# A change to a kernel

A Trainium2 kernel in Tile. Each change is traced through the code before it is run; then its result is given, and at the end why.

## The inputs

From the reference program:

~~~python
D_MODEL = 1024
BATCH = 1
SEQ = 256
DEPTH = 2
DEC_BATCH = 1
DEC_SEQ = 512
PAST_LEN = 128
EPS = 1e-6
NEG_INF = -1e30
Q_BLOCK = 128
CONV_CH = 256
CONV_WIDTH = 31
SGU_CH = 256
SGU_GROUPS = 4
SGU_CHUNK = 128
MLA_HEADS = 4
MLA_Q_RANK = 256
MLA_KV_RANK = 128
MLA_NOPE = 64
MLA_ROPE = 32
MLA_V = 64
MLA_THETA = 10000.0
DIL_GROUPS = ((128, 1), (512, 4), (2048, 16))
N_DIL = 3
DIL_HEADS = 4
DIL_HEAD_DIM = 64
ROPE_THETA = 500000.0
ROPE_DIMS = DIL_HEAD_DIM // 4
N_BRANCH = 4
D_FF = 2816
FFN_CONV_WIDTH = 3
N_A = 2 * CONV_CH
N_B = 2 * SGU_CH
N_C = MLA_Q_RANK + MLA_KV_RANK + MLA_ROPE
N_D = 3 * N_DIL * DIL_HEADS * DIL_HEAD_DIM
N_G = N_BRANCH * D_MODEL
N_IN = N_A + N_B + N_C + N_D + N_G
IN_SPLITS = (N_A, N_A + N_B, N_A + N_B + N_C, N_A + N_B + N_C + N_D)
kernel_name = 'hybrid_gated_encoder'
~~~

The reference program's inputs, by name, type and shape:

~~~text
x_prompt: float32 [1, 256, 1024]
x_sample: float32 [1, 512, 1024]
attn_norm: float32 [2, 1024]
w_in: float32 [2, 1024, 7840]
conv_w: float32 [2, 31, 256]
conv_b: float32 [2, 256]
conv_ln_g: float32 [2, 256]
conv_ln_b: float32 [2, 256]
conv_w_o: float32 [2, 256, 1024]
sgu_ln_g: float32 [2, 256]
sgu_ln_b: float32 [2, 256]
sgu_w_s: float32 [2, 4, 128, 128]
sgu_b_s: float32 [2, 4, 128]
sgu_w_o: float32 [2, 256, 1024]
mla_g_cq: float32 [2, 256]
mla_g_ckv: float32 [2, 128]
mla_w_uq: float32 [2, 256, 384]
mla_w_ukv: float32 [2, 128, 512]
mla_g_qn: float32 [2, 96]
mla_g_kn: float32 [2, 96]
mla_w_o: float32 [2, 256, 1024]
dil_g_qn: float32 [2, 64]
dil_g_kn: float32 [2, 64]
dil_w_o: float32 [2, 256, 1024]
w_out: float32 [2, 1024, 1024]
ffn_norm: float32 [2, 1024]
ffn_w_up: float32 [2, 1024, 5632]
ffn_conv_w: float32 [2, 3, 5632]
ffn_conv_b: float32 [2, 5632]
ffn_w_down: float32 [2, 2816, 1024]
~~~

## The kernel

This version passes the check below. Parts that the changes do not touch are left out, as marked.

~~~python
import math
from contextlib import ExitStack, contextmanager
import numpy as np
import concourse.bass as bass
import concourse.tile as tile
from concourse import mybir
F32 = mybir.dt.float32
F32R = mybir.dt.float32r
I32 = mybir.dt.int32
AF = mybir.ActivationFunctionType
ALU = mybir.AluOpType
AX = mybir.AxisListType
DEPTH = 2
EPS = 1e-6
BIG = 1e30
NS, NP = 512, 256
NT = NS + NP
SEQS = ((0, 4), (4, 2))
GATE_ORDER = (2, 1, 3, 0)
NFF = 22
FF_PLAIN = 2
# ... lines 22 to 28 stand in the diff
def _table(dst, items):
    o = 0
    for name, n in items:
        dst[name] = (o, n)
        o += n
    return o
N_MC = _table(MC, (("conv_w", 62), ("conv_b", 2), ("cln_g", 2), ("cln_b", 2), ("sgu_b", 4), ("gcq", 2), ("gckv", 1), ("mrow", 64), ("drow", 32), ("mcol", 2), ("dcol", 2)))
N_FC = _table(FC, (("an", 8), ("fn", 8), ("fw", 132), ("fb", 44)))
N_HC = _table(HC, (("ident", 128), ("qs", 1), ("m0", 256), ("m2s", 128), ("m1p", 128), ("m2p", 128),
                   ("dc0", 48), ("ds0", 48), ("dc1", 48), ("ds1", 48), ("mc", 96), ("ms", 96)))
N_HK = N_HC - 384
def fm_units(w):
    K, M = w.shape
    a = w.reshape(K // 512, 4, 128, M // 128, 128).transpose(3, 0, 2, 1, 4)
    return a.reshape(M // 128, K // 512, 128, 512)
def layer_units(i, l):
    w_in = i["w_in"][l]
    out = []
    def tok(w):
        for k in range(w.shape[0] // 128):
            out.append(w[128 * k:128 * k + 128])
    def pair(w):
        K, M = w.shape
# ... lines 52 to 63 left out
    for b in GATE_ORDER:
        fg = fm_units(w_in[:, 3744 + 1024 * b:3744 + 1024 * b + 1024])
        fo = wo[b].reshape(2, 128, 4, 2, 128).transpose(2, 1, 3, 0, 4).reshape(4, 128, 512)
        for m in range(8):
            out.extend(fg[m])
            if m % 2 == 0:
                out.append(fo[m // 2])
# ... lines 71 to 75 left out
    for step in FF_SEQ:
        j0 = step[1]
        if step[0] == "u":
            out.extend(fu[j0])
            out.extend(fu[NFF + j0])
        else:
            n = step[2]
            w = wd[128 * j0:128 * (j0 + n)]
# ... lines 84 to 91 left out
def host_consts():
# ... lines 93 to 108 left out
    for nm, pos in (("0", nat), ("1", dil)):
        a, b = rope_np(pos.reshape(-1), 16, 500000.0)
        put("dc" + nm, a.reshape(128, 48))
        put("ds" + nm, b.reshape(128, 48))
# ... lines 113 to 117 left out
def layer_consts(i, l):
# ... lines 119 to 123 left out
    def col(a):
        return a.reshape(-1, 128).T
    put(c, MC, "conv_w", i["conv_w"][l].T.reshape(2, 128, 31).transpose(1, 0, 2))
    put(c, MC, "conv_b", col(i["conv_b"][l]))
    put(c, MC, "cln_g", col(i["conv_ln_g"][l]))
    put(c, MC, "cln_b", col(i["conv_ln_b"][l]))
    put(c, MC, "sgu_b", i["sgu_b_s"][l].T)
    put(c, MC, "gcq", col(i["mla_g_cq"][l]))
    put(c, MC, "gckv", col(i["mla_g_ckv"][l]))
# ... lines 133 to 141 left out
    put(f, FC, "an", col(i["attn_norm"][l]))
    put(f, FC, "fn", col(i["ffn_norm"][l]))
    put(f, FC, "fw", i["ffn_conv_w"][l].T.reshape(44, 128, 3).transpose(1, 0, 2))
    put(f, FC, "fb", col(i["ffn_conv_b"][l]))
# ... lines 146 to 150 left out
class Feed:
    def __init__(self, out, a, b=None, name=None, eng=None, done=(), last=0):
        self.out, self.a, self.b, self.name, self.eng = out, a, b, name, eng
        self.done, self.last = done, last
def layer_feeds(l, widths):
    n = len(widths)
    n_ff = sum(4 if x[0] == "u" else 2 * x[2] for x in FF_SEQ)
    out, late = [], []
    pool, dve = (lambda nc: nc.gpsimd), (lambda nc: nc.vector)
    def plain(u):
        return Feed("raw", u, done=(u,), last=u)
    u = l * n
    out += [plain(u + i) for i in range(n - n_ff)]
    u += n - n_ff
# ... lines 165 to 173 stand in the diff
        s1, s2, s4 = (f"s{x}_{u}" for x in (1, 2, 4))
        out += [Feed("raw", a11, last=a11), Feed("raw", a12, last=a12)] + late
        out += [
            Feed("sum", a21, a22, s1, pool, last=a22),
            Feed("sum", s1, a11, s2, dve, done=(s1,), last=a22),
            Feed("sum", s2, a12, s4, pool, done=(s2, s4, a12), last=a22),
            Feed("in", a21, a11, None, dve, done=(a21, a11), last=a22),
        ]
        late = [plain(a22)]
        u += 4
    assert u == l * n + n and not late
    return out
class Units:
    def __init__(self, net, n, w):
        self.net, self.n, self.w, self.have = net, n, w, []
    def __len__(self):
        return self.n * (512 // self.w)
    def __getitem__(self, k):
        per = 512 // self.w
        while len(self.have) <= k // per:
            self.have.append(self.net.unit())
        hi, lo = self.have[k // per]
# ... lines 196 to 204 stand in the diff
    NB = 24
    def __init__(self, ctx, tc, depth, widths, xin, wu, mcd, fcd, mud, hcd, out):
        self.tc, self.nc, self.depth, self.widths = tc, tc.nc, depth, widths
        self.xin, self.wu, self.mcd, self.fcd, self.mud, self.out = xin, wu, mcd, fcd, mud, out
        self.hcd = hcd
        def pool(name, **kw):
            return ctx.enter_context(tc.tile_pool(name=name, bufs=1, **kw))
        self.pc = pool("const")
        self.pw = pool("w")
        self.ph = pool("h")
        self.pd = pool("dram", space=bass.MemoryType.DRAM)
        self.n = 0
        self.now = 0.0
        self.fast, self.slow = [], []
        self.di = self.live = 0
        self.feeds = [f for l in range(depth) for f in layer_feeds(l, widths)]
        self.fs = self.fh = self.fl = 0
        self.raws, self.sums, self.ready = {}, {}, []
        self.t_raw, self.t_src, self.t_hi, self.src, self.hi = {}, {}, {}, {}, {}
# ... lines 224 to 234 left out
    def phase(self, name, ns, nmm):
        with self.tc.tile_pool(name=name, bufs=1) as self.pm, \
                self.tc.tile_pool(name=name + "ps", bufs=1, space=bass.MemoryType.PSUM) as self.pps:
            self.ns, self.nmm = ns, nmm
            yield
    def nm(self, s):
        self.n += 1
        return f"{s}_{self.n}"
    def mm_ps(self):
        return self.pps.tile([128, 1024], F32, tag="mm", name=self.nm("mm"), bufs=self.nmm)
    def ps(self, shape=(128, 512)):
        return self.pps.tile(list(shape), F32, tag="ps", name=self.nm("ps"), bufs=8 - 2 * self.nmm)
    def st(self, n):
        return self.pc.tile([128, n], F32, tag=f"st{(n + 7) // 8}", name=self.nm("st"), bufs=8)
    def b(self, shape=(128, NT), dt=F32):
        return self.ph.tile(list(shape), dt, tag="b", name=self.nm("b"), bufs=self.NB)
    def s(self, n=512):
        return self.pm.tile([128, n], F32, tag="s", name=self.nm("s"), bufs=self.ns)
    def q(self, us):
        self.now += us
        self.pump()
        self.step(self.now)
    def step(self, t):
        for e in list(self.fast):
            while e[0] <= t:
                try:
                    e[0] = max(e[0], self.now - 2.0) + next(e[1])
                except StopIteration:
                    self.fast.remove(e)
                    break
        if self.slow and self.slow[0][0] <= t:
            e = self.slow[0]
            try:
                e[0] = max(e[0], self.now - 2.0) + next(e[1])
            except StopIteration:
                self.slow.pop(0)
                if self.slow:
                    self.slow[0][0] = self.now
    def go_fast(self, gen, delay=0.0):
        self.fast.append([self.now + delay, gen])
    def go(self, gen):
# ... lines 276 to 281 stand in the diff
            self.now = max(self.now, t)
            self.step(self.now)
    def pump(self):
        more = True
        while more:
            more = False
# ... lines 288 to 305 stand in the diff
            self.di += 1
    def can_sum(self):
# ... lines 308 to 314 stand in the diff
        f = self.feeds[self.fs]
        if f.out == "raw":
            self.src[self.fs] = self.raws[f.a]
            self.t_src[self.fs] = self.now
        else:
# ... lines 320 to 326 stand in the diff
            f.eng(self.nc).tensor_add(o, a, b)
            self.src[self.fs] = o
            self.t_src[self.fs] = self.now + self.T_SUM
        self.fs += 1
# ... lines 331 to 337 stand in the diff
        self.fh += 1
# ... lines 339 to 345 stand in the diff
            (self.sums if isinstance(k, str) else self.raws).pop(k)
        self.fl += 1
    def unit(self):
        while not self.ready:
            if self.fl < self.fh:
                self.put_lo()
            elif self.fh < self.fs:
                self.put_hi()
            else:
                self.load_raw()
                self.put_src()
        self.load_raw()
        return self.ready.pop(0)
    def units(self, n, w):
        return Units(self, n, w)
    def release(self):
        self.live -= 1
    def split(self, hi, lo, src, scale=1.0):
        nc = self.nc
        if isinstance(scale, float) and scale == 1.0:
            nc.scalar.copy(hi, src)
            nc.vector.tensor_sub(lo, src, hi.bitcast(F32))
        else:
            nc.scalar.activation(hi, src, AF.Identity, scale=scale)
            nc.vector.scalar_tensor_tensor(lo, src, scale, hi.bitcast(F32), op0=ALU.mult, op1=ALU.subtract)
    def fm(self, segs, wts, xs, rel=0, k0=0, more=False):
        nc = self.nc
        K = len(xs)
        us = 3 * sum(c1 - c0 for _, c0, c1 in segs) / 2400.0
        for k in range(K):
            wh, wl = wts[k0 + k]
            xh, xl = xs[k]
            for i, (w, x) in enumerate(((wh, xh), (wh, xl), (wl, xh))):
                for ap, c0, c1 in segs:
                    nc.tensor.matmul(ap, w, x[:, c0:c1], start=(k == 0 and i == 0 and not more),
                                     stop=(k == K - 1 and i == 2), skip_group_check=more)
            if rel and k % rel == rel - 1:
                self.release()
            self.q(us)
    def halves(self, p):
        return ((p[:, 0:HALF], 0, HALF), (p[:, 512:512 + HALF], HALF, NT))
    def full(self, p):
        return ((p[:, 0:NS], 0, NS), (p[:, NS:NT], NS, NT))
    def tr(self, out, x):
        self.nc.tensor.transpose(out, x, self.ident)
    def tm(self, outs, wts, rel=0):
        nc = self.nc
        n = outs[0][0].shape[-1]
        for k in range(8):
            hh, hl = self.hs[k]
            wh, wl = wts[k]
            for ap, cols in outs:
                for i, (x, w) in enumerate(((hh, wh), (hh, wl), (hl, wh))):
                    nc.tensor.matmul(ap, x[:, cols], w, start=(k == 0 and i == 0), stop=(k == 7 and i == 2))
            if rel and k % rel == rel - 1:
# ... lines 401 to 406 left out
    def norm_begin(self):
        t = self.pc.tile([128, NT], F32, tag="ssq", name=self.nm("ssq"))
        self.ssq = t
        self.rbc = t
        self.rt = {0: self.pc.tile([128, 8], F32, tag="rt0", name=self.nm("rt0"), bufs=2),
                   NS: self.pc.tile([128, 4], F32, tag="rt1", name=self.nm("rt1"), bufs=2)}
        self.xg = {0: [], NS: []}
        self.hs = [(self.ph.tile([128, NT], F32R, tag="hh", name=self.nm("hh"), bufs=8),
                    self.ph.tile([128, NT], F32R, tag="hl", name=self.nm("hl"), bufs=8)) for _ in range(8)]
    def x_gen(self, k, x, g, c0, c1):
        nc = self.nc
        hi, lo = (t[:, c0:c1] for t in self.hs[k])
        nc.scalar.activation(hi, x[:, c0:c1], AF.Identity, scale=g[:, k:k + 1])
# ... lines 420 to 425 left out
        nc.vector.scalar_tensor_tensor(lo, x[:, c0:c1], g[:, k:k + 1], hi.bitcast(F32), op0=ALU.mult,
# ... lines 427 to 429 left out
    def x_in(self, k, x, g, c0, c1):
        e = [self.now, self.x_gen(k, x, g, c0, c1)]
        self.xg[c0].append(e)
        e[0] += next(e[1])
        self.fast.append(e)
# ... lines 435 to 444 left out
    def sq_in(self, k, x, c0, c1):
        e = [self.now, self.sq_gen(k, x, c0, c1)]
        self.xg[c0].append(e)
        e[0] += next(e[1])
        self.fast.append(e)
    def hnorm_gen(self, c0, g):
        nc = self.nc
        self.x_done(c0)
        n = HALF // 128
        stp = self.ps()
# ... lines 455 to 458 left out
        nc.vector.tensor_scalar(ms, stp[:, 0:n], 1.0 / 1024, EPS, op0=ALU.mult, op1=ALU.add)
        del stp
        r = self.rsqrt(ms, n)
        yield 3.0
        dg = self.s(HALF)
        for t in range(n):
            nc.vector.tensor_scalar_mul(dg[:, 128 * t:128 * t + 128], self.ident, r[:, t:t + 1])
        yield 1.0
        bc = self.ps()
        nc.tensor.matmul(bc[:, 0:HALF], self.ones, dg, start=True, stop=True)
        del dg
        yield 0.7
        cols = slice(c0, c0 + HALF)
# ... lines 472 to 517 stand in the diff
            for dt in e[1]:
                if n is not None and e[2] >= n:
                    e[0] = self.now + dt
                    return
            self.fast = [x for x in self.fast if x is not e]
    def x_done(self, c0):
        for e in self.xg[c0]:
            self.run_out(e)
        self.xg[c0] = []
    def norm_gen(self, c0, dil, after, e):
        nc = self.nc
        n = 4 if c0 == 0 else 2
        self.x_done(c0)
        cols = [slice(c0 + 128 * t, c0 + 128 * t + 128) for t in range(n)]
        if dil:
            cols += [slice(c0 + t, c0 + 128 * n, n) for t in range(n)]
        stp = self.ps()
        for i, c in enumerate(cols):
            nc.tensor.matmul(stp[:, i:i + 1], self.ssq[:, c], self.ones[:, 0:1], start=True, stop=True)
        w = len(cols)
        ms = self.st(w)
        nc.vector.tensor_scalar(ms, stp[:, 0:w], 1.0 / 1024, EPS, op0=ALU.mult, op1=ALU.add)
# ... lines 540 to 547 left out
        bc = self.ps()
        nc.tensor.matmul(bc[:, 0:128 * n], self.ones, dg, start=True, stop=True)
        yield 0.5
        nc.scalar.copy(self.rbc[:, c0:c0 + 128 * n], bc[:, 0:128 * n])
    def norm(self, c0, dil, delay, after=5.5):
        e = [self.now + delay, None, 0]
        e[1] = self.norm_gen(c0, dil, after, e)
        self.nrm[c0] = e
        self.fast.append(e)
    def finish(self, c0, n=None):
        e = self.nrm.get(c0)
        if e and not (n is not None and e[2] >= n):
            self.run_out(e, n)
    def r_of(self, g, t):
        r, n, i = (self.rt[0], 4, t) if t < 4 else (self.rt[NS], 2, t - 4)
# ... lines 563 to 566 left out
    def to_bin(self, b, src, t, scale=1.0):
        nc = self.nc
        p = self.ps([128, 2, 128])
        for f in range(2):
            self.tr(p[:, f, :], src[:, 128 * f:128 * f + 128])
        for f in range(2):
            self.split(b[f][0][:, 128 * t:128 * t + 128], b[f][1][:, 128 * t:128 * t + 128], p[:, f, :], scale)
    def rope_tables(self, dst, cos, sin, row, n, sc):
# ... lines 575 to 577 left out
        for i, tb in enumerate((cos, sin)):
# ... lines 579 to 582 left out
    def rope(self, eng, r, tab, t, nt, n):
        nc = self.nc
        shp = [128, 2 * nt, 4, 2 * n]
        w = self.pm.tile(shp, F32, tag="rt", name=self.nm("rt"), bufs=1)
# ... lines 587 to 592 left out
    def pipe(self, jobs, w):
        n = len(jobs)
        for i in range(n + 2):
            for group in (((0, 0), (6, 2)), ((1, 0), (3, 1)), ((2, 0), (4, 1), (5, 2))):
                for f, back in group:
                    j = i - back - int(f == 6)
                    if 0 <= j < n:
                        jobs[j][f]()
                yield w / 3.0
        for j in (n - 1,):
            jobs[j][6]()
    def mla_proj(self):
        nc = self.nc
        us = self.units(8, 416)
# ... lines 607 to 609 left out
        for ts in ((0, 1, 2, 3), (4, 5)) if self.l == 0 else ((0, 1), (2, 3), (4, 5)):
            c0 = NS * int(ts[0] == 4)
            self.x_done(c0)
            if self.l == 0 and c0:
                ps = [self.ps() for _ in ts]
            else:
                ps = [p[:, o:o + 512] for p in [self.mm_ps() for _ in ts[::2]] for o in (0, 512)]
            self.tm([(p[:, 0:416], slice(128 * t, 128 * t + 128)) for t, p in zip(ts, ps)], us, rel=int(ts[-1] == 5))
            self.finish(c0, 1)
            for t, p in zip(ts, ps):
                c = self.b((128, 416))
                nc.scalar.activation(c, p[:, 0:416], AF.Identity, scale=self.r_of(0, t))
                self.cz.append(c)
                self.go_fast(self.mla_sums(t, c), 4.0 + 1.5 * (t - ts[0]))
# ... lines 624 to 630 left out
    def mla(self):
# ... lines 632 to 661 left out
        held = []
        for t in range(8):
# ... lines 664 to 671 left out
            cols = slice(128 * t, 128 * t + 128)
# ... lines 673 to 713 left out
        jobs = []
# ... lines 715 to 719 left out
    def mla_job(self, t0, n, t, hh, qkT, v, b, sh):
# ... lines 721 to 741 left out
        def copy():
            e["PT"] = PT = self.s(S)
            pt = e.pop("pt")
            if hh % 2:
                nc.scalar.copy(PT, pt[:, 0:S])
            else:
                nc.vector.tensor_copy(PT, pt[:, 0:S])
# ... lines 749 to 775 left out
    def dil_proj(self, g):
        nc = self.nc
        us = self.units(8, 512)
        qT = [self.b() for _ in range(2)]
        kT = [self.b() for _ in range(2)]
        for t in range(0, 6, 2):
# ... lines 782 to 784 left out
            zs = [p[:, 0:512], p[:, 512:1024]]
# ... lines 786 to 795 left out
        us = self.units(4, 256)
# ... lines 797 to 816 left out
    def dil_norm(self, g, t, ds, ss, qT, kT):
# ... lines 818 to 830 left out
        for x in range(2):
# ... lines 832 to 834 left out
            cols = slice(128 * (t + x), 128 * (t + x) + 128)
# ... lines 836 to 839 left out
    def dil_attn(self, g, qT, kT, v):
# ... lines 841 to 860 left out
        jobs = []
# ... lines 862 to 868 left out
    def dil_job(self, g, si, t0, n, i0, nt, par, qT, kT, v, vs, sh):
        nc = self.nc
        if g == 0:
            lo, hi = max(0, 128 * i0 - 64), min(128 * n, 128 * i0 + 192)
# ... lines 873 to 916 left out
        def copy():
            pt = e.pop("pt")
            e["PT"] = PT = self.s().rearrange("p (a q) -> p a q", a=4)
            if W == 192:
                for z, (a, c, _) in enumerate(blocks):
                    nc.vector.tensor_copy(PT[0:c - a, 2 * z:2 * z + 2, :], pt[0:c - a, 2 * z:2 * z + 2, :])
            else:
                nc.vector.tensor_copy(PT, pt)
# ... lines 925 to 950 left out
    def dil_merge(self):
# ... lines 952 to 954 left out
        def load(t):
            mg, stt = self.b((128, 3, 256)), self.st(24)
            src = self.do[:, 128 * t:128 * t + 128, :].rearrange("g p c -> p g c")
            nc.sync.dma_start(out=mg, in_=src[:, :, 0:256])
            nc.sync.dma_start(out=stt.rearrange("p (g c) -> p g c", g=3), in_=src[:, :, 256:264])
            return mg, stt.rearrange("p (g c) -> p g c", g=3)
# ... lines 961 to 1010 left out
    def conv_post(self, hc):
# ... lines 1012 to 1056 left out
        for t0, n in SEQS:
            S = 128 * n
            cols = slice(128 * t0, 128 * (t0 + n))
# ... lines 1060 to 1072 left out
    def sgu(self):
        us = self.units(8, 512)
# ... lines 1075 to 1078 left out
        for t in range(0, 6, 2):
            p = self.mm_ps()
            self.tm([(p[:, 512 * x:512 * x + 512], slice(128 * (t + x), 128 * (t + x) + 128)) for x in range(2)], us,
                    rel=int(t == 4))
# ... lines 1083 to 1086 left out
    def sgu_tile(self, t, p, u, v):
# ... lines 1088 to 1094 left out
        nc.vector.tensor_scalar(q, q, 0.044715, 1.0, op0=ALU.mult, op1=ALU.add)
# ... lines 1096 to 1100 left out
        nc.vector.scalar_tensor_tensor(v, q[:, 256:512], 1.0, v, op0=ALU.add, op1=ALU.mult)
        nc.vector.scalar_tensor_tensor(u, q[:, 0:256], 1.0, u, op0=ALU.add, op1=ALU.mult)
# ... lines 1103 to 1111 left out
    def sgu_mix(self, t, U, V, b):
        nc = self.nc
        for i, f in enumerate((nc.gpsimd.tensor_mul, nc.gpsimd.tensor_add)):
            f(V, V, self.sln[:, 256 * i:256 * i + 256].unsqueeze(1).broadcast_to([128, 2, 256]))
        yield 4.0
        po = self.ps([128, 2, 256])
        for g in range(4):
            c = slice(64 * g, 64 * g + 64)
# ... lines 1120 to 1129 left out
    def gating(self, bi, first, last):
        nc = self.nc
        b = self.bins[bi]
        for m in range(8):
            p = self.mm_ps()
            self.fm(self.full(p), self.units(2, 128), self.hs, rel=4)
            if m % 2 == 0:
                wo = self.units(1, 128)
            t = self.b()
            nc.vector.tensor_mul(t, p[:, 0:NT], self.rbc)
            nc.scalar.activation(t, t, AF.Tanh, scale=0.5)
            ys = self.ps(), self.ps((128, 256))
            segs = ((ys[0], 0, NS), (ys[1], NS, NT))
            self.fm(segs, wo, b, rel=2 * (m % 2), k0=2 * (m % 2))
            for y, c0, c1 in segs:
                nc.vector.scalar_tensor_tensor(t[:, c0:c1], t[:, c0:c1], 1.0, y, op0=ALU.add, op1=ALU.mult)
            if first:
                self.acc.append(t)
                continue
            a = self.acc[m]
            nc.gpsimd.tensor_add(a, a, t)
            if last:
                hi, lo = self.b(dt=F32R), self.b(dt=F32R)
                self.mg.append((hi, lo))
                self.go_fast(self.late_split(hi, lo, a), 2.0)
                self.acc[m] = None
        self.bins[bi] = None
    def late_split(self, hi, lo, a):
        nc = self.nc
        nc.scalar.activation(hi, a, AF.Identity, scale=0.5)
        yield 1.2
        nc.vector.scalar_tensor_tensor(lo, a, 0.5, hi.bitcast(F32), op0=ALU.mult, op1=ALU.subtract)
        yield 0.0
    def x_update(self, ps, x, m, g, c0, c1):
        self.nc.vector.tensor_add(x[:, c0:c1], x[:, c0:c1], ps)
        for a, b in ((0, NS), (NS, NT)):
            if c0 <= a and b <= c1:
                self.x_in(m, x, g, a, b)
    LAG = 4
    def add_x(self, p, x, m):
        self.nc.vector.tensor_add(x.rearrange("p (a c) -> p a c", a=2), x.rearrange("p (a c) -> p a c", a=2),
                                  p.rearrange("p (a c) -> p a c", a=2)[:, :, 0:HALF])
    def save_x(self, m, x, c0, c1):
        self.nc.sync.dma_start(out=self.xsp[m, :, c0:c1], in_=x[:, c0:c1])
        yield 0.0
    def proj_out(self):
        nc = self.nc
        self.xs = []
        self.norm_begin()
        self.xg = {0: [], HALF: []}
        src = self.xin if self.l == 0 else self.xsp
        for m in range(8):
            x = self.b()
            nc.sync.dma_start(out=x, in_=src[m])
            self.xs.append(x)
        for m in range(8 - self.LAG):
            p = self.mm_ps()
            self.fm(self.halves(p), self.units(2, 128), self.mg, rel=4)
            self.add_x(p, self.xs[m], m)
            self.sq_in(m, self.xs[m], 0, HALF)
            self.sq_in(m, self.xs[m], HALF, NT)
            self.go_fast(self.save_x(m, self.xs[m], 0, NT), 2.0)
        jobs = [(m, self.units(2, 128)) for m in range(8 - self.LAG, 8)]
        for c0 in (0, HALF):
            for i, (m, us) in enumerate(jobs):
                if i % 2 == 0:
                    p = self.mm_ps()
                pp = p[:, 512 * (i % 2):512 * (i % 2) + HALF]
                self.fm(((pp, c0, c0 + HALF),), us, self.mg, 4 if c0 else 0)
                x = self.xs[m][:, c0:c0 + HALF]
                nc.vector.tensor_add(x, x, pp)
                self.sq_in(m, self.xs[m], c0, c0 + HALF)
# ... lines 1202 to 1224 stand in the diff
    def ffn_conv(self, u, z, col, c0, c1):
        nc = self.nc
        w = self.f("fw")
        n = c1 - c0
        nc.vector.scalar_tensor_tensor(u[:, c0 + 1:c1], z[:, 0:n - 1], w[:, 3 * col:3 * col + 1], u[:, c0 + 1:c1],
                                       op0=ALU.mult, op1=ALU.add)
        nc.vector.scalar_tensor_tensor(u[:, c0:c1 - 1], z[:, 1:n], w[:, 3 * col + 2:3 * col + 3], u[:, c0:c1 - 1],
                                       op0=ALU.mult, op1=ALU.add)
# ... lines 1233 to 1246 stand in the diff
        cols = [c + j for j in range(FF_PLAIN) for c in (0, NFF)]
# ... lines 1248 to 1279 stand in the diff
        one = lambda x: [tuple(t[:, x] for t in h) for h in self.hs]
        b11, b21, b22 = one(a)[0:4], one(a)[4:8], one(b)[4:8]
        p = self.mm_ps()
        X, Y = p[:, 0:HALF], p[:, 512:512 + HALF]
        z1, z2 = self.s(NT), self.s(NT)
        def prod(ap, xs, more=False):
            self.fm(((ap, 0, HALF),), self.units(1, 128), xs, 4, more=more)
        prod(X, b11)
        nc.scalar.copy(z1[:, a], X)
        prod(Y, b21)
        nc.vector.tensor_add(z1[:, a], z1[:, a], Y)
        self.ffn_rest()
        Z = self.mm_ps()[:, 0:HALF]
        prod(Z, self.tx["T1"])
        nc.scalar.activation(z2[:, b], Z, AF.Identity, scale=-1.0)
        prod(X, self.tx["T2"], True)
        nc.scalar.copy(z1[:, b], X)
# ... lines 1297 to 1306 stand in the diff
            return
        j, X, z2, u1 = self.rest
# ... lines 1309 to 1321 stand in the diff
        nc.gpsimd.tensor_mul(t, t, b)
        yield 3.0
        nc.scalar.activation(hi, t, AF.Identity, scale=0.5)
        yield 1.2
        nc.vector.scalar_tensor_tensor(lo, t, 0.5, hi.bitcast(F32), op0=ALU.mult, op1=ALU.subtract)
        yield 0.0
    def ffn(self):
        nc = self.nc
# ... lines 1330 to 1385 stand in the diff
        fct = self.pc.tile([128, N_FC], F32, tag="fc", name=self.nm("fc"), bufs=2)
        self.nc.sync.dma_start(out=fct, in_=self.fcd[l])
        return fct
    def run(self):
        nc, tc = self.nc, self.tc
        self.xsp = self.pd.tile([8, 128, NT], F32, tag="xsp", name="xsp", bufs=1)
        self.hc = self.pc.tile([128, N_HK], F32, tag="hc", name="hc")
        self.ident = self.h("ident")
        self.ones = self.pc.tile([128, 128], F32, tag="ones", name="ones")
        self.mhalf = self.pc.tile([128, 16], F32, tag="mhalf", name="mhalf")
        nc.vector.memset(self.ones, 1.0)
        nc.vector.memset(self.mhalf, -0.5)
        with self.phase("first", 4, 2):
            self.fct = self.load_fc(0)
            self.norm_begin()
            xs = [self.b() for _ in range(8)]
            ds = [(xs[k][:, c0:c1], self.xin[k, :, c0:c1]) for c0, c1 in ((0, NS), (NS, NT)) for k in range(8)]
            ds.insert(8, (self.hc[:, 0:128], self.hcd[:, 0:128]))
            ds = iter(ds)
            def load():
                d = next(ds, None)
                if d:
                    nc.sync.dma_start(out=d[0], in_=d[1])
            load()
            for k in range(5):
                self.load_raw(k + 1)
                load()
            load()
            for c0, c1 in ((0, NS), (NS, NT)):
                for k in range(8):
                    if c0 == 0:
# ... lines 1417 to 1419 left out
                        self.load_raw(3)
                        load()
                        load()
                    self.x_in(k, xs[k], self.f("an"), c0, c1)
# ... lines 1424 to 1426 left out
        for l in range(self.depth):
            self.l = l
            nfct = self.load_fc(l + 1) if l + 1 < self.depth else None
# ... lines 1430 to 1433 left out
            with self.phase(f"ffn{l}", 6, 3):
                if nfct is not None:
# ... lines 1436 to 1439 left out
    def mixer(self):
        nc, pm = self.nc, self.pm
        self.mct = pm.tile([128, N_MC], F32, tag="mc", name=self.nm("mc"))
        nc.sync.dma_start(out=self.mct, in_=self.mcd[self.l])
        self.do = self.pd.tile([3, NT, 264], F32, tag="do", name=self.nm("do"), bufs=2)
        self.rc = self.b((128, 384))
        nc.sync.dma_start(out=self.rc, in_=self.hcd[:, N_HK:N_HC])
        self.dtab = pm.tile([128, 2, 2, 6, 2, 16], F32, tag="dtab", name=self.nm("dtab"))
# ... lines 1448 to 1451 left out
        self.go_fast(self.dil_tables(), 14.0)
        hc = self.conv_proj()
        ed = ec
        for g in range(3):
            t = self.dil_proj(g)
            self.drain(ed)
# ... lines 1458 to 1460 left out
        del hc, t
# ... lines 1462 to 1465 left out
        self.drain(em)
        self.gating(3, False, False)
        self.drain(ea)
        self.gating(0, False, True)
        self.drain()
def build(tc, depth, widths, xin, wu, mcd, fcd, mud, hcd, out):
    with ExitStack() as ctx:
        net = Net(ctx, tc, depth, widths, xin, wu, mcd, fcd, mud, hcd, out)
        with tc.manual_schedule():
            net.run()
def pack(inputs, depth=DEPTH):
    i = {k: np.asarray(v) for k, v in inputs.items()}
    x = np.concatenate([i["x_sample"][0], i["x_prompt"][0]], axis=0)
    xin = np.ascontiguousarray(x.T).reshape(8, 128, NT)
    us = [layer_units(i, l) for l in range(depth)]
    wu = np.zeros((depth, len(us[0]), 128, 512), np.float32)
    for l in range(depth):
        for n, u in enumerate(us[l]):
            wu[l, n, :, :u.shape[1]] = u
    cs = [layer_consts(i, l) for l in range(depth)]
    return [u.shape[1] for u in us[0]], {
# ... lines 1487 to 1493 left out
def kernel(**inputs):
    import concourse.bacc as _bacc
    from concourse.bass_utils import run_bass_kernel_spmd as _run
    nc = _bacc.Bacc("TRN2", target_bir_lowering=False, num_devices=1)
    widths, arrays = pack(inputs)
    args = [nc.dram_tensor(n, a.shape, F32, kind="ExternalInput").ap() for n, a in arrays.items()]
    out = nc.dram_tensor("out", (8, 128, NT), F32, kind="ExternalOutput").ap()
# ... lines 1501 to 1505 left out
~~~

## The check

Each version is built for the chip and then run in the instruction-level simulator with its race detector on. The run must end, and the outputs must be finite and agree with the reference within bounds. A version can fail by a data race, a semaphore race, a deadlock, NaN or inf, wrong values, a read of memory that it has not written, or a refusal by the build. The simulator fills memory that was never written with NaN and refuses most reads of bytes that still belong to an earlier tile. Tile gives a tile its slot at its first write; tiles of one tag take their slots in the order in which the code first writes them, while other ready work may be reordered; a deadlock over slots is found when the kernel is built.

## Change 1, to the kernel above

~~~diff
--- before.py
+++ after.py
@@ -22,7 +22,8 @@
 HALF = NT // 2
 FF_SEQ = (("u", 0), ("u", 1), ("u", 2), ("u", 3), ("d", 0, 2), ("u", 4), ("u", 5), ("u", 6), ("d", 2, 4), ("u", 7),
           ("u", 8), ("u", 9), ("u", 10), ("d", 6, 4), ("u", 11), ("u", 12), ("u", 13), ("u", 14), ("d", 10, 4),
-          ("u", 15), ("u", 16), ("u", 17), ("u", 18), ("u", 19), ("d", 14, 4), ("u", 20), ("u", 21), ("d", 18, 4))
+          ("u", 15), ("u", 16), ("u", 17), ("u", 18), ("u", 19), ("d", 14, 2), ("u", 20), ("u", 21), ("d", 16, 2),
+          ("d", 18, 4))
 MC = {}
 FC = {}
 HC = {}
@@ -165,9 +166,9 @@
     for step in FF_SEQ:
         if step[0] == "d" or step[1] < FF_PLAIN:
             c = 2 * step[2] if step[0] == "d" else 4
-            out += late
+            new = [plain(u + i) for i in range(c)]
+            out += new[:1] + late + new[1:]
             late = []
-            out += [plain(u + i) for i in range(c)]
             u += c
             continue
         a11, a12, a21, a22 = range(u, u + 4)
@@ -196,9 +197,10 @@
         o = self.w * (k % per)
         return hi[:, o:o + self.w], lo[:, o:o + self.w]
 class Net:
-    WB = 8
-    RB = 6
+    WB = 9
+    RB = 9
     SB = 3
+    NW = 25
     T_HI = 3.0
     T_SUM = 1.8
     T_LO = 0.7
@@ -276,6 +278,9 @@
         e = [self.now, gen]
         self.slow.append(e)
         return e
+    def drain_one(self):
+        self.now = max(self.now, min(x[0] for x in self.fast))
+        self.step(self.now)
     def drain(self, e=None):
         while (e in self.slow) if e is not None else (self.slow or self.fast):
             t = min([x[0] for x in self.fast] + [x[0] for x in self.slow[:1]])
@@ -288,18 +293,22 @@
             if self.fl < self.fh and self.t_hi[self.fl] + self.T_LO <= self.now:
                 self.put_lo()
                 more = True
-            if self.fh < self.fs and self.live < self.WB and self.t_src[self.fh] <= self.now:
+            if self.fh < self.fs and self.live < self.WB and self.room(0, 1) and self.t_src[self.fh] <= self.now:
                 self.put_hi()
                 more = True
             if self.can_sum() and self.t_due() <= self.now:
                 self.put_src()
                 more = True
             self.load_raw()
-    def load_raw(self, most=None):
-        while self.di < self.depth * len(self.widths) and len(self.raws) < (self.RB if most is None else most):
+    def room(self, n, live=0):
+        return 2 * (self.live + live) + len(self.raws) + len(self.sums) + n <= self.NW
+    def w(self, n, name, dt=F32):
+        return self.pw.tile([128, n], dt, tag="w", name=self.nm(name), bufs=self.NW)
+    def load_raw(self, most=RB):
+        while self.di < self.depth * len(self.widths) and len(self.raws) < most and self.room(1, 1):
             l, i = divmod(self.di, len(self.widths))
             n = self.widths[i]
-            raw = self.pw.tile([128, n], F32, tag="raw", name=self.nm("raw"), bufs=self.RB)
+            raw = self.w(n, "raw")
             self.nc.sync.dma_start(out=raw, in_=self.wu[l, i, :, 0:n])
             self.raws[self.di] = raw
             self.t_raw[self.di] = self.now
@@ -308,7 +317,7 @@
         if self.fs >= len(self.feeds):
             return False
         f = self.feeds[self.fs]
-        return f.last < self.di and not (f.out == "sum" and len(self.sums) >= self.SB)
+        return f.last < self.di and not (f.out == "sum" and (len(self.sums) >= self.SB or not self.room(1)))
     def t_due(self):
         return self.t_raw[self.feeds[self.fs].last] + self.T_HI
     def put_src(self):
@@ -320,7 +329,7 @@
             a = self.sums[f.a] if isinstance(f.a, str) else self.raws[f.a]
             b = self.raws[f.b]
             if f.out == "sum":
-                o = self.pw.tile([128, 512], F32, tag="sum", name=self.nm("sum"), bufs=self.SB)
+                o = self.w(512, "sum")
                 self.sums[f.name] = o
             else:
                 o = a
@@ -331,7 +340,7 @@
     def put_hi(self):
         raw = self.src[self.fh]
         self.live += 1
-        hi = self.pw.tile(list(raw.shape), F32R, tag="whi", name=self.nm("whi"), bufs=self.WB)
+        hi = self.w(raw.shape[1], "whi", F32R)
         self.nc.scalar.copy(hi, raw)
         self.hi[self.fh] = hi
         self.t_hi[self.fh] = self.now
@@ -339,7 +348,7 @@
     def put_lo(self):
         f = self.feeds[self.fl]
         raw, hi = self.src.pop(self.fl), self.hi.pop(self.fl)
-        lo = self.pw.tile(list(raw.shape), F32R, tag="wlo", name=self.nm("wlo"), bufs=self.WB)
+        lo = self.w(raw.shape[1], "wlo", F32R)
         self.nc.vector.tensor_sub(lo, raw, hi.bitcast(F32))
         self.ready.append((hi, lo))
         for k in f.done:
@@ -472,46 +481,60 @@
         nc.scalar.copy(self.rbc[:, cols], bc[:, 0:HALF])
         del bc
         yield 0.5
+        late = None
         for k in range(8):
             h = self.xs[k][:, cols]
             nc.vector.scalar_tensor_tensor(h, h, g[:, k:k + 1], self.rbc[:, cols], op0=ALU.mult, op1=ALU.mult)
-            self.split(self.hs[k][0][:, cols], self.hs[k][1][:, cols], h)
+            late = self.split_late(late, self.hs[k][0][:, cols], self.hs[k][1][:, cols], h)
             yield 1.1
+        self.split_late(late)
     def hnorm(self, c0, delay, g):
         e = [self.now + delay, None, 0]
         e[1] = self.hnorm_gen(c0, g)
         self.nrm[c0] = e
         self.fast.append(e)
+    def split_late(self, late, hi=None, lo=None, src=None):
+        if hi is not None:
+            self.nc.scalar.copy(hi, src)
+        if late is not None:
+            self.nc.vector.tensor_sub(late[1], late[2], late[0].bitcast(F32))
+        return hi, lo, src
     def t_gen(self):
         nc = self.nc
         a, b = slice(0, HALF), slice(HALF, NT)
         x1, x2 = self.xs[0:4], self.xs[4:8]
         t12, t4 = [None] * 4, [None] * 4
         self.tx = {"T1": [], "T2": [], "T3": [], "T4": []}
+        late = None
         for k in range(4):
             nc.vector.tensor_sub(x1[k][:, a], x1[k][:, a], x1[k][:, b])
             t12[k] = self.b(dt=F32R), self.b(dt=F32R)
-            self.split(t12[k][0][:, a], t12[k][1][:, a], x1[k][:, a])
+            late = self.split_late(late, t12[k][0][:, a], t12[k][1][:, a], x1[k][:, a])
             self.tx["T1"].append(tuple(t[:, a] for t in t12[k]))
-            yield 1.0
+            yield 1.1
         for k in range(4):
-            nc.gpsimd.tensor_sub(x1[k][:, b], x2[k][:, b], x1[k][:, b])
+            nc.vector.tensor_sub(x1[k][:, b], x2[k][:, b], x1[k][:, b])
             nc.vector.scalar_tensor_tensor(x2[k][:, b], x2[k][:, b], -1.0, x1[k][:, a], op0=ALU.mult, op1=ALU.subtract)
-            self.split(t12[k][0][:, b], t12[k][1][:, b], x2[k][:, b])
+            late = self.split_late(late, t12[k][0][:, b], t12[k][1][:, b], x2[k][:, b])
             self.tx["T2"].append(tuple(t[:, b] for t in t12[k]))
-            yield 1.5
-        for k in range(4):
-            self.split(self.hs[k][0][:, b], self.hs[k][1][:, b], x1[k][:, b])
-            self.tx["T3"].append(tuple(t[:, b] for t in self.hs[k]))
-            yield 0.8
+            yield 1.7
         for k in range(4):
             nc.vector.scalar_tensor_tensor(x2[k][:, a], x2[k][:, b], -1.0, x2[k][:, a], op0=ALU.mult, op1=ALU.subtract)
             if k % 2 == 0:
                 t4 = self.b(dt=F32R), self.b(dt=F32R)
             c = (a, b)[k % 2]
-            self.split(t4[0][:, c], t4[1][:, c], x2[k][:, a])
+            late = self.split_late(late, t4[0][:, c], t4[1][:, c], x2[k][:, a])
             self.tx["T4"].append(tuple(t[:, c] for t in t4))
-            yield 1.5
+            yield 1.1
+        self.split_late(late)
+    def t3_gen(self):
+        late = None
+        b = slice(HALF, NT)
+        for k in range(4):
+            late = self.split_late(late, self.hs[k][0][:, b], self.hs[k][1][:, b], self.xs[k][:, b])
+            self.tx["T3"].append(tuple(t[:, b] for t in self.hs[k]))
+            yield 0.8
+        self.split_late(late)
         self.xs = None
     def run_out(self, e, n=None):
         if any(x is e for x in self.fast):
@@ -1202,23 +1225,13 @@
                 self.go_fast(self.save_x(m, self.xs[m], c0, c0 + HALF), 1.5)
             self.hnorm(c0, 3.0, self.f("fn"))
     def lagged(self, jobs, g, fin):
-        early = []
-        for m, us, xs, x, rel in jobs[0:6]:
-            if len(early) % 2 == 0:
-                pp = self.mm_ps()
-            early.append(pp[:, 512 * (len(early) % 2):512 * (len(early) % 2) + 512])
-            self.fm(((early[-1], 0, NS),), us, xs[:-1])
         self.drain()
         for c0, c1 in ((0, NS), (NS, NT)):
             for i, (m, us, xs, x, rel) in enumerate(jobs):
-                if early:
-                    p = early.pop(0)
-                    self.fm(((p, c0, c1),), us, xs[-1:], 0, len(xs) - 1, more=True)
-                else:
-                    if i % 2 == 0:
-                        pp = self.mm_ps()
-                    p = pp[:, 512 * (i % 2):512 * (i % 2) + 512]
-                    self.fm(((p[:, 0:c1 - c0], c0, c1),), us, xs, rel if c0 else 0)
+                if i % 2 == 0:
+                    pp = self.mm_ps()
+                p = pp[:, 512 * (i % 2):512 * (i % 2) + 512]
+                self.fm(((p[:, 0:c1 - c0], c0, c1),), us, xs, rel if c0 else 0)
                 self.x_update(p[:, 0:c1 - c0], x, m, g, c0, c1)
                 fin(m, x, c0, c1)
             self.norm(c0, True, 4.5)
@@ -1233,14 +1246,13 @@
     def ffn_mid(self, u, z, col):
         self.nc.scalar.activation(u, z, AF.Identity, scale=self.f("fw")[:, 3 * col + 1:3 * col + 2],
                                   bias=self.f("fb")[:, col:col + 1])
-    def ffn_u(self, z, col):
-        u = self.s(NT)
+    def ffn_u(self, u, z, col):
         self.ffn_mid(u, z, col)
+        yield 1.3
         for c0, c1 in ((0, NS), (NS, NT)):
             self.ffn_conv(u, z[:, c0:c1], col, c0, c1)
-        return u
     def flat(self, p):
-        z = self.s(NT)
+        z = self.b()
         self.nc.scalar.copy(z.rearrange("p (a c) -> p a c", a=2), p.rearrange("p (a c) -> p a c", a=2)[:, :, 0:HALF])
         return z
     def ffn_plain(self):
@@ -1248,32 +1260,41 @@
         n = 3
         wts = [self.units(2, 128) for _ in cols[:n]]
         ps = [self.mm_ps() for _ in cols[:n]]
+        zs = []
         for c0 in (0, HALF):
             o = 512 * int(c0 > 0)
             self.finish(c0)
-            for w, p in zip(wts, ps):
-                self.fm(((p[:, o:o + HALF], c0, c0 + HALF),), w, self.hs, 4 * int(c0 > 0))
-        e = [self.now + 0.5, self.t_gen()]
-        self.fast.append(e)
-        us = []
-        for col in cols[:n]:
-            z = self.flat(ps.pop(0))
-            us.append(self.ffn_u(z, col))
-            del z
-            if len(us) == 2:
-                self.ffn_gate(0, *us)
-                us = []
-        for j, col in enumerate(cols[n:]):
+            if c0:
+                e = [self.now, self.t_gen()]
+                self.fast.append(e)
+            for i, w in enumerate(wts):
+                self.fm(((ps[i][:, o:o + HALF], c0, c0 + HALF),), w, self.hs, 4 * int(c0 > 0))
+                if c0:
+                    zs.append(self.flat(ps[i]))
+                    ps[i] = None
+        for col in cols[n:]:
             p = self.mm_ps()
-            self.fm(self.halves(p), self.units(2, 128), self.hs, 4)
-            us.append(self.ffn_u(self.flat(p), col))
-            if len(us) == 2:
-                self.ffn_gate(1 + j // 2, *us)
-                us = []
+            w = self.units(2, 128)
+            self.fm(((p[:, 512:512 + HALF], HALF, NT),), w, self.hs)
+            if col == cols[-1]:
+                self.run_out(e)
+                e = [self.now, self.t3_gen()]
+                self.fast.append(e)
+            self.fm(((p[:, 0:HALF], 0, HALF),), w, self.hs, 4)
+            zs.append(self.flat(p))
         self.run_out(e)
-    def ffn_gate(self, j, a, b):
+        for j in range(FF_PLAIN):
+            self.go_fast(self.ffn_block(j, *zs[2 * j:2 * j + 2]), 1.0 + 9.0 * j)
+    def ffn_block(self, j, z1, z2):
+        u = []
+        for z, col in ((z1, j), (z2, NFF + j)):
+            u.append(self.s(NT))
+            yield from self.ffn_u(u[-1], z, col)
+            yield 2.5
+        yield from self.ffn_glu(*u, z2, *self.ffn_g(j))
+    def ffn_g(self, j):
         self.gs[j] = self.b(dt=F32R), self.b(dt=F32R)
-        self.go_fast(self.ffn_glu(a, b, *self.gs[j]), 0.5)
+        return self.gs[j]
     def ffn_seven(self, j):
         nc = self.nc
         a, b = slice(0, HALF), slice(HALF, NT)
@@ -1297,10 +1318,10 @@
         prod(Z, b22, True)
         nc.vector.tensor_add(z1[:, b], z1[:, b], Z)
         del Z
-        u1 = self.ffn_u(z1, j)
-        del z1
         prod(X, self.tx["T3"], True)
         nc.vector.tensor_sub(z2[:, b], z2[:, b], X)
+        u1 = self.s(NT)
+        self.go_fast(self.ffn_u(u1, z1, j), 0.5)
         self.rest = (j, X, z2, u1)
     def ffn_rest(self):
         if self.rest is None:
@@ -1309,13 +1330,14 @@
         self.rest = None
         self.fm(((X, 0, HALF),), self.units(1, 128), self.tx["T4"], 4, more=True)
         self.nc.scalar.activation(z2[:, 0:HALF], X, AF.Identity, scale=-1.0)
-        del X
-        u2 = self.ffn_u(z2, NFF + j)
-        del z2
-        self.ffn_gate(j, u1, u2)
-    def ffn_glu(self, a, b, hi, lo):
-        nc = self.nc
-        t = self.s(NT)
+        self.go_fast(self.ffn_last(j, u1, z2), 0.5)
+    def ffn_last(self, j, u1, z2):
+        u2 = self.s(NT)
+        yield from self.ffn_u(u2, z2, NFF + j)
+        yield 2.0
+        yield from self.ffn_glu(u1, u2, z2, *self.ffn_g(j))
+    def ffn_glu(self, a, b, t, hi, lo):
+        nc = self.nc
         nc.scalar.activation(t, a, AF.Tanh, scale=0.5)
         yield 1.2
         nc.vector.scalar_tensor_tensor(t, t, 1.0, a, op0=ALU.add, op1=ALU.mult)
@@ -1330,56 +1352,49 @@
         self.gs = gs = {}
         self.rest = None
         last_l = self.l == self.depth - 1
-        xr = {}
-        def load(m):
-            xr[m] = self.pm.tile([128, NT], F32, tag="xr", name=self.nm("xr"), bufs=3)
-            nc.sync.dma_start(out=xr[m], in_=self.xsp[m])
+        def add(m, y):
+            nc.gpsimd.dma_start(out=self.xsp[m], in_=y, accum_op=ALU.add)
+            yield 0.0
         self.ffn_plain()
         for step in FF_SEQ[FF_PLAIN:]:
             j0 = step[1]
             if step[0] == "u":
                 self.ffn_seven(j0)
                 continue
+            n = step[2]
+            while any(j not in gs for j in range(j0, j0 + n)):
+                self.drain_one()
+            xs = [gs.pop(j) for j in range(j0, j0 + n)]
+            if step != FF_SEQ[-1]:
+                for m in range(8):
+                    p = self.mm_ps()
+                    o = n * (m % (4 // n))
+                    if o == 0:
+                        us = self.units(1, 128)
+                    self.fm(self.full(p), us, xs, n * int(o + n == 4), o)
+                    y = self.pm.tile([128, NT], F32, tag="y", name=self.nm("y"), bufs=3)
+                    nc.scalar.copy(y, p[:, 0:NT])
+                    self.go_fast(add(m, y), 1.0)
+                    if o + n == 4:
+                        self.ffn_rest()
+                continue
             self.ffn_rest()
-            n = step[2]
-            last = step == FF_SEQ[-1]
-            xs = [gs.pop(j) for j in range(j0, j0 + n)]
-            if not last or last_l:
-                load(0)
-                early = []
-                if last:
-                    for m in range(3):
-                        early.append((self.mm_ps(), self.units(1, 128)))
-                        self.fm(self.full(early[m][0]), early[m][1], xs[:-1])
-                    self.drain()
-                for m in range(8):
-                    if m < 7:
-                        load(m + 1)
-                    if early:
-                        p, us = early.pop(0)
-                        self.fm(self.full(p), us, xs[-1:], 1, n - 1, more=True)
-                    else:
-                        p = self.mm_ps()
-                        o = n * (m % (4 // n))
-                        if o == 0:
-                            us = self.units(1, 128)
-                        self.fm(self.full(p), us, xs, n * int(o + n == 4), o)
-                    x = xr.pop(m)
-                    nc.vector.tensor_add(x, x, p[:, 0:NT])
-                    if last:
-                        nc.sync.dma_start(out=self.out[m], in_=x)
-                    else:
-                        self.go_fast(self.save_x(m, x, 0, NT), 1.5)
-                continue
+            self.drain()
             self.tx = None
             xx = []
             for m in range(8):
                 x = self.b()
                 nc.sync.dma_start(out=x, in_=self.xsp[m])
                 xx.append(x)
-            jobs = []
-            for m in range(8):
-                jobs.append((m, self.units(1, 128), xs, xx[m], 4))
+            if last_l:
+                self.drain()
+                for m in range(8):
+                    p = self.mm_ps()
+                    self.fm(self.full(p), self.units(1, 128), xs, 4)
+                    nc.vector.tensor_add(xx[m], xx[m], p[:, 0:NT])
+                    nc.sync.dma_start(out=self.out[m], in_=xx[m])
+                continue
+            jobs = [(m, self.units(1, 128), xs, xx[m], 4) for m in range(8)]
             self.norm_begin()
             self.lagged(jobs, self.nan, lambda m, x, c0, c1: nc.sync.dma_start(out=self.xsp[m, :, c0:c1], in_=x[:, c0:c1]))
     def load_fc(self, l):
~~~

### Trace

1. Hunks in order.
 - `FF_SEQ`: `("d", 14, 4)` becomes `("d", 14, 2)`, then `("d", 16, 2)` after u21, then `("d", 18, 4)`.
 - `layer_feeds`: the pending `late` feed moves behind the first unit of a "d" step.
 - `Net`: tags raw, sum, whi and wlo merge into "w" with `NW = 25`; `room` guards; `WB = 9`, `RB = 9`.
 - `hnorm_gen`, `t_gen`, new `t3_gen`: the lo subtraction runs one trip late; T3 is separated.
 - `lagged`: the early matmuls go.
 - `ffn_u`, `flat`, `ffn_plain`, `ffn_block`, `ffn_last`, `ffn_glu`: generators; z in tag "b"; z2 serves as t.
 - `ffn`: tag "xr" becomes "y", and partial products reach `xsp` by an accumulating DMA.

2. Unit order. For n=2, m=0 fetches new[0] with o=0; m=1 has o=2, and `if o + n == 4: self.ffn_rest()` fetches `late`; m=2 fetches new[1]. For n=4, m=0 fetches new[0], rest takes `late`, m=1 takes new[1]. Both equal `new[:1] + late + new[1:]`. The final d finds `self.rest` None, since ("d",16,2) cleared u21. The count is still 4 per u and 44 for the d steps. The packing of n=2 is partly unprinted, but ("d",0,2) already uses it.

3. Space of "w": 25 slots of 2 KiB against 6+3+8+8 = 25 before, so no growth. "y" replaces "xr" with 3 tiles of the same shape.

4. Can "w" be overcommitted? `unit` calls `put_hi` without `room`, so forced calls matter. There `ready` is empty and fl equals fh, so `live` is what the consumer holds. The largest hold is 8 (`tm` over 8 units, four `units(2, 128)` in `proj_out`, eight in `lagged`). At the eighth, live is 7 and 2*8 + raws + sums must be at most 25; raws is at most 9. Sums must then be 0: in `proj_out` the nine raws are the eighth unit and the eight plain FFN units, so no u2 sum can start; in `lagged` the following units are next-layer plain ones. In `ffn_plain` the sixth hold gives 2*6 + 9 + 3 = 24. The sevens hold one at a time. The bound is met.

5. Does the stock starve a forced `put_src`? In a seven, the old a22 plus four new raws make 5, sums at most 3, live at most 2, so `room(1, 1)` admits loads. `load_raw(self, most=RB)` takes the class-body value. Slots free only after instructions already issued, because each pop or `release` follows the last read.

6. Delayed splits. In `t_gen` trip k issues hi for k and lo for k-1, whose source must still be intact. Loop 1 trip 3 leaves x1[3][:, a]; loop 2 trip 0 alters x1[0][:, b] and x2[0][:, b]. Loop 2 trip 3 leaves x2[3][:, b]; loop 3 trip 0 writes x2[0][:, a]. Neither is overwritten, and each generator closes with `self.split_late(late)`. `finish` and `run_out` exhaust the generators, so no reader precedes the last lo.

7. T3 overwrites hs[0..3][:, b]. Are those columns still needed? The three first columns read them in the c0=HALF pass. The fourth issues `((p[:, 512:512 + HALF], HALF, NT),)` first, and only then starts `t3_gen`; the later fm reads 0:HALF. b22 uses hs[4..7]. T3 keeps reading x1, which `t_gen` finished by the `run_out(e)` before it. The order is right.

8. Tag "b", 24 slots. In `ffn_plain`: xs 8, t12 8, t4 4, zs 4 = 24, and no gs yet. After T3, xs are free: tx 12, zs 4, gs 0 to 3 are 8, again 24. At ("d",14,2) pairs 14 to 19 exist, 12 + 12 = 24. At ("d",16,2) pairs 16 to 21 exist, again 24. A d with four blocks reaches five pairs, 22. At the last d, gs 8 and xx 8. The limit is touched, not crossed.

9. Tag "s", 6 slots. u1 is first written 0.5 µs after its seven; z1 of the next seven follows its first product at 1.92. When block 1 overlaps, live are its two u, z2, u1 and the new z1, five. Block 1 finishes with its u at 10 + 7.6 + 1.2 = 18.8, before u2 of seven 2 appears at about 17.3 − 1.92 + 4.3 = 19.7. That sum was loose; redone: seven 2 has six products, 11.52, rest ends at 11.52 + 5.76 = 17.28, u2 at 17.78. Live at that moment: two block u, z2, u1, new z1, u2, six. New z2 is first written after product T1, at 19.2, when block u are free. Six is allowed, and it fits.

10. `gs[j]` is set by `ffn_g` before hi and lo are written. Can a d step read them too early? `while any(j not in gs ...)` tests only the name. For ("d",2,4), pair 5: rest in seven 6 ends at S+5.76, `ffn_last` at 6.26, `ffn_u` ends 7.56, glu 9.56, stt and mul 10.76, hi 13.76, lo 14.96. The d starts at S+13.44 and reaches k=3 after three `q` of 0.96, at 16.32. lo is issued first by 1.36 µs. ("d",6,4) and ("d",10,4) repeat this. For ("d",0,2), pair 1: block 1 starts at 10, glu at 17.6, lo at 23.0; the d starts at 11.52 + 13.44 = 24.96. ("d",14,2) and ("d",16,2) use old pairs; the last d calls `self.drain()` before its matmuls. These times are the generator clock, which fixes program order at build.

11. ffn_last reads u1: `ffn_u(u1, z1, j)` ends 1.8 µs after its seven, rest comes at least 3.84 µs after. z2 as t is written by Tanh after the last `ffn_conv` read of z2. Both are in order.

12. PSUM in d: X's tile is held over m=0 and, for n=2, m=1; three "mm" tiles cover X and two p. A p frees after its ACT copy. X keeps accumulating in a bank no other live tile shares. `lagged` without early parts starts each group with `start`.

13. Accumulating DMA. The Trainium skill's DMA page permits accumulation only from GpSimd, which `nc.gpsimd.dma_start(..., accum_op=ALU.add)` obeys, and warns that an accumulate beside another access of the same bytes loses a write unless the earlier semaphore is waited for. `xsp` is a tile of the `dram` pool, so its write after write and read after write are tracked dependencies and Tile makes the waits. Program order: `save_x` is issued 1.5 to 2.0 µs after its column, well before any d; every `add` is issued 1.0 µs after its copy; the last d drains before `in_=self.xsp[m]`. The y copies come at least 1.92 µs apart, so each `add` precedes slot reuse. Each DMA names its elements once, float32 on both sides.

14. Other legality: `t_gen` moves a subtraction from GpSimd to VectorE, SBUF only. `nc.scalar.copy(y, p[:, 0:NT])` reads PSUM on ACT, which may. The final layer loads xx, adds p and stores `out`.

15. Weighing: no certain fault is found. The riskiest accesses are the pairs named in `gs` before they are written, closed by the order in step 10 with 1.36 µs to spare, and the accumulates into `xsp`, closed by its being a tracked tile and by `self.drain()`. The remaining doubt is in the exactly full tags "b" and "s" and the accumulate's tracking. The forecast is a pass.

Verdict before the run: it passes the check (chance of passing: 77 in 100).

### Result

The version passed the check. It also gave the right result on a Trainium2 chip.

## Why change 1 passed

A near version deadlocked:

~~~text
DeadlockException: Deadlock detected!
Tile s_1487_8245 (needed by I-8308, InstActivation from kernel.py::1305) is waiting for a slot of tag 's' of pool 'ffn0' (bufs=6); all of that tag's slots are held by s_1463_8103, s_1472_8155, s_1484_8241, s_1486_8244, s_1490_8260, s_1496_8298.
If the tiles on a line above must be live at the same time, raise bufs= for their tag or give some of them another tag.
  line 1505, in kernel: with tile.TileContext(nc) as tc:
~~~

From that version to this one:

~~~diff
--- before.py
+++ after.py
@@ -520,8 +520,4 @@
             yield 1.7
         for k in range(4):
-            late = self.split_late(late, self.hs[k][0][:, b], self.hs[k][1][:, b], x1[k][:, b])
-            self.tx["T3"].append(tuple(t[:, b] for t in self.hs[k]))
-            yield 0.8
-        for k in range(4):
             nc.vector.scalar_tensor_tensor(x2[k][:, a], x2[k][:, b], -1.0, x2[k][:, a], op0=ALU.mult, op1=ALU.subtract)
             if k % 2 == 0:
@@ -531,4 +527,12 @@
             self.tx["T4"].append(tuple(t[:, c] for t in t4))
             yield 1.1
+        self.split_late(late)
+    def t3_gen(self):
+        late = None
+        b = slice(HALF, NT)
+        for k in range(4):
+            late = self.split_late(late, self.hs[k][0][:, b], self.hs[k][1][:, b], self.xs[k][:, b])
+            self.tx["T3"].append(tuple(t[:, b] for t in self.hs[k]))
+            yield 0.8
         self.split_late(late)
         self.xs = None
@@ -1249,5 +1253,5 @@
             self.ffn_conv(u, z[:, c0:c1], col, c0, c1)
     def flat(self, p):
-        z = self.s(NT)
+        z = self.b()
         self.nc.scalar.copy(z.rearrange("p (a c) -> p a c", a=2), p.rearrange("p (a c) -> p a c", a=2)[:, :, 0:HALF])
         return z
@@ -1271,5 +1275,11 @@
         for col in cols[n:]:
             p = self.mm_ps()
-            self.fm(self.halves(p), self.units(2, 128), self.hs, 4)
+            w = self.units(2, 128)
+            self.fm(((p[:, 512:512 + HALF], HALF, NT),), w, self.hs)
+            if col == cols[-1]:
+                self.run_out(e)
+                e = [self.now, self.t3_gen()]
+                self.fast.append(e)
+            self.fm(((p[:, 0:HALF], 0, HALF),), w, self.hs, 4)
             zs.append(self.flat(p))
         self.run_out(e)
@@ -1370,4 +1380,5 @@
                 continue
             self.ffn_rest()
+            self.drain()
             self.tx = None
             xx = []
~~~

The place closest to breaking is tag `s`, six slots in `ffn0`. `flat` now writes `z = self.b()`, so the four plain columns stay out of it. Half a microsecond after the rest in the second seven the count reaches exactly six: two block `u`, the first seven's `z2`, `u1`, the new `z1`, and `u2`. The next `z2` is first written after the block's `u` tiles have had their last reads.

The near version had `z = self.s(NT)`. Its message names `s_1487_8245`, needed by an InstActivation. That tile and holder `s_1486_8244` carry consecutive numbers, which fits `z1, z2 = self.s(NT), self.s(NT)`; the waiter is likely `nc.scalar.activation(z2[:, b], Z, AF.Identity, scale=-1.0)` in the first seven. The other holders are likely three plain z tiles and block 0's two `u`. That makes seven tiles for six slots, and the `ffn_glu` steps after the Tanh, which would free some, are written later.

The deciding rule comes from the message, the check's text and `with tc.manual_schedule():`: a first write waits for a slot of its tag, and where the order of its engine is fixed as written, everything written after it on that engine waits behind it. In tag `b` the plain phase needs at most 8 + 8 + 4 + 4 = 24 of 24 slots, so the moved tiles fit.

The trace in hindsight. The forecast was right. Step 9 decided it: its corrected count gives six in `s`, without the plain z tiles, and step 8 found room for them in `b`. Step 8 has a false count, "tx 12, zs 4, gs 0 to 3 are 8, again 24": pair 3's hi and lo are written during `("d", 0, 2)`, which starts at 24.96, after block 1's lo at 23.0, so no plain z is needed then and the count is 20. The plain phase's 24 is only an upper bound: `self.run_out(e)` has written the last reads of `x2` in `t_gen` before the fourth `flat` is written. The true 24s are `("d", 14, 2)` and `("d", 16, 2)`. Step 13 rested on the builder tracking `xsp` for accumulating writes; the pass in the simulator and on the chip bears that out for this run. Step 2 rested partly on unprinted packing. The doubt over the full tags is settled: the build finished.

To carry over. When gate code is turned into delayed generators, count the tiles of each tag live at every first write in written order, including the inputs still waiting for a generator, against that tag's bufs.
